# A change to a kernel

A Trainium2 kernel in Tile. Each change is traced through the code before it is run; then its result is given, and at the end why.

## The inputs

From the reference program:

~~~python
D_MODEL = 1024
BATCH = 1
SEQ = 1024
DEPTH = 1
MIX_WIDTH = D_MODEL
HGRN_WIDTH = MIX_WIDTH // 2
HGRN_HEADS = 4
HGRN_HEAD_DIM = HGRN_WIDTH // HGRN_HEADS
CONV_WIDTH = MIX_WIDTH - HGRN_WIDTH
CONV_GROUPS = 8
CONV_K = 3
FFN_CONV_K = 3
D_FF = 2816
CHUNK = 64
EPS = 1e-6
IN_COLS = 4 * HGRN_WIDTH + 3 * CONV_WIDTH
kernel_name = "hgrn2_shortconv_parallel_hybrid"
_drawn_inputs = setup_inputs
def setup_inputs(seed: int = 0) -> dict:
    key = jax.random.key(seed)
    ks = jax.random.split(key, 14)
    f32 = jnp.float32
    def gain(k, shape):
        return 1.0 + 0.05 * jax.random.normal(k, shape, f32)
    return {
        "x": jax.random.normal(ks[0], (BATCH, SEQ, D_MODEL), f32),
        "lb_param": jax.random.normal(ks[1], (DEPTH, HGRN_WIDTH), f32),
        "w_in": jax.random.normal(ks[2], (DEPTH, D_MODEL, IN_COLS), f32) * D_MODEL ** -0.5,
        "w_out": jax.random.normal(ks[3], (DEPTH, MIX_WIDTH, D_MODEL), f32) * MIX_WIDTH ** -0.5,
        "conv_w": jax.random.normal(ks[4], (DEPTH, CONV_K, CONV_WIDTH), f32) * CONV_K ** -0.5,
        "ffn_w_up": jax.random.normal(ks[5], (DEPTH, D_MODEL, 2 * D_FF), f32) * D_MODEL ** -0.5,
        "ffn_conv_w": jax.random.normal(ks[6], (DEPTH, FFN_CONV_K, 2 * D_FF), f32) * FFN_CONV_K ** -0.5,
        "ffn_w_down": jax.random.normal(ks[7], (DEPTH, D_FF, D_MODEL), f32) * D_FF ** -0.5,
        "hgrn_norm_g": gain(ks[8], (DEPTH, HGRN_WIDTH)),
        "pre_mix_g": gain(ks[9], (DEPTH, D_MODEL)),
        "post_mix_g": gain(ks[10], (DEPTH, D_MODEL)),
        "pre_ffn_g": gain(ks[11], (DEPTH, D_MODEL)),
        "post_ffn_g": gain(ks[12], (DEPTH, D_MODEL)),
    }
def setup_inputs(seed=0):
    import zlib
    import numpy as np
    out = dict(_drawn_inputs(seed))
    spreads = {}
    factors = {'hgrn_norm_g': 2.737}
    for name, (base, spread) in spreads.items():
        noise = np.random.default_rng([zlib.crc32(name.encode()), seed]).standard_normal(out[name].shape)
        drawn = base * np.exp(spread * noise) if base else spread * noise
        out[name] = __import__('jax').numpy.asarray(drawn.astype(out[name].dtype))
    for name, factor in factors.items():
        out[name] = (out[name] * factor).astype(out[name].dtype)
    return out
~~~

## The kernel

This version passes the check below. Parts that the changes do not touch are left out, as marked.

~~~python
from collections import deque
from contextlib import ExitStack
import numpy as np
import concourse.bass as bass
import concourse.tile as tile
from concourse import mybir
from concourse._compat import with_exitstack
F32 = mybir.dt.float32
F32R = mybir.dt.float32r
I32 = mybir.dt.int32
U8 = mybir.dt.uint8
AF = mybir.ActivationFunctionType
ALU = mybir.AluOpType
P = 128
D = 1024
T = 1024
TH = 512
NH = 2
KD = D // P
H = 4
C = 128
NC_H = TH // C
FF = 2816
NF = FF // P
NG = NF // 2
KH = KD // 2
EPS = 1e-6
LEVELS = (1, 2, 4, 8, 16, 32, 64)
X = 8 * C
WARM = 9
V_LB, V_HG, V_PRE, V_PREF, V_CONV, V_FCONV = 0, 4, 8, 16, 24, 36
V_N = V_FCONV + 3 * 2 * NF
N_MASK = C + C * len(LEVELS)
@with_exitstack
def decoder_kernel(ctx: ExitStack, tc: tile.TileContext, x, xT, w_sq, w_cv, w_out, w_up, w_dn,
                   vecs, post_g, ident_d, masks_d, out):
    nc = tc.nc
    PSUM = bass.MemoryType.PSUM
    cp = ctx.enter_context(tc.tile_pool(name="const", bufs=1))
    scope1, scope_m, scope_z, scope2 = ExitStack(), ExitStack(), ExitStack(), ExitStack()
    hp = ctx.enter_context(tc.tile_pool(name="halves", bufs=1))
    zp = scope1.enter_context(tc.tile_pool(name="z", bufs=1))
    wp = scope1.enter_context(tc.tile_pool(name="w", bufs=3))
    mp = scope_m.enter_context(tc.tile_pool(name="rows", bufs=1, side="right"))
    zh = scope_z.enter_context(tc.tile_pool(name="z_early", bufs=1, side="right"))
    ap = scope2.enter_context(tc.tile_pool(name="act", bufs=1, side="right"))
    dp = ctx.enter_context(tc.tile_pool(name="scratch", bufs=1, space=bass.MemoryType.DRAM))
    scope_ps = ExitStack()
    ps_mm = scope_ps.enter_context(tc.tile_pool(name="ps_mm", bufs=4, space=PSUM))
    ps_ax = scope_ps.enter_context(tc.tile_pool(name="ps_ax", bufs=4, space=PSUM))
    vec = cp.tile([P, V_N], F32, name="vec")
    ones = cp.tile([P, P], F32, name="ones")
    ident = cp.tile([P, P], F32, name="ident")
    m_diag = zp.tile([P, C], U8, name="m_diag")
    m_lev = zp.tile([P, len(LEVELS), 2, H, 64], U8, name="m_lev")
    conv_halo = zp.tile([P, 4, 2], F32, name="conv_halo")
    warm = cp.tile([P, 1], F32, name="warm")
    nc.scalar.dma_start(vec[:], vecs)
    nc.vector.memset(ones[:], 1.0)
    neg = cp.tile([P, KH], F32, name="neg")
    nc.vector.tensor_scalar(neg[:], vec[:, V_PREF : V_PREF + KH], -1.0, None, ALU.mult)
    nc.scalar.activation(warm[:], ones[:, 0:1], AF.Exp)
    ones_r = zp.tile([P, P], F32R, name="ones_r")
    nc.vector.tensor_copy(ones_r[:], ones[:])
    pw = ps_ax.tile([P, P], F32, tag="ax", name="pw")
    for _ in range(WARM):
        nc.tensor.matmul(pw[:], ones[:], ones[:], start=True, stop=True)
    x1_d = dp.tile([NH, NC_H, P, D], F32, name="x1_d")
    a1_d = dp.tile([P, KD, TH], F32, name="a1_d")
    s_d = dp.tile([P, 7, NG, TH], F32, name="s_d")
    f_d = dp.tile([NF, P, 2, TH], F32, name="f_d")
    def vcol(i):
        return vec[:, i : i + 1]
    def cv(name, dt=F32, shape=(P, TH)):
        return ap.tile(list(shape), dt, tag="cv", bufs=5, name=name)
    def hslot(name):
        return hp.tile([P, TH], F32R, tag="h", bufs=16, name=name)
    def mslot(name):
        return mp.tile([P, D], F32, tag="m", bufs=4, name=name)
    def xslot(name):
        return ap.tile([P, TH], F32, tag="x", bufs=4, name=name)
    smalls = [mp]
    def small(name, n=4):
        return smalls[0].tile([P, n], F32, tag="small", bufs=24, name=name)
    def aux(name, shape=(P, TH)):
        return ps_ax.tile(list(shape), F32, tag="ax", name=name)
    def post_gain(i, pool):
        t = pool.tile([P, D], F32, tag="pg", bufs=1, name=f"pg{i}")
        nc.sync.dma_start(t[:], post_g[i].partition_broadcast(P))
        return t
    def split(src, hi, lo):
        nc.scalar.copy(hi, src)
        nc.vector.tensor_tensor(lo, src, hi.bitcast(F32), ALU.subtract)
    def load_w(src, shape, name, pieces=1, queue=None, gains=None):
        raw = wp.tile(list(shape), F32, tag="wraw", bufs=3, name=f"r_{name}")
        hi = wp.tile(list(shape), F32R, tag="whi", name=f"h_{name}")
        lo = wp.tile(list(shape), F32R, tag="wlo", name=f"l_{name}")
# ... lines 98 to 113 left out
        return hi, lo
    def rstd(ssq, n, name, more=None):
        w = ssq.shape[1]
        t = small(f"rt_{name}", 2 * w)
        r = small(f"rs_{name}", w)
        v, u, y = t[:, :w], t[:, w:], r[:]
        a2 = 8.0 / 3.0
        nc.vector.tensor_scalar(v, ssq, a2**4 / n, a2**4 * EPS, ALU.mult, ALU.add)
        if more is not None:
            nc.vector.scalar_tensor_tensor(v, more, a2**4 / n, v, ALU.mult, ALU.add)
        nc.vector.tensor_scalar(y.bitcast(I32), v.bitcast(I32), -0.5, float(0x5F3759DF), ALU.mult, ALU.add)
        for i in range(2):
            nc.vector.scalar_tensor_tensor(u, y, a2 ** (-2 * i), y, ALU.mult, ALU.mult)
            nc.vector.tensor_tensor(u, u, v, ALU.mult)
            nc.vector.scalar_tensor_tensor(u, u, -10.0 / 3.0, u, ALU.add, ALU.mult)
            nc.vector.scalar_tensor_tensor(y, u, 5.0, y, ALU.add, ALU.mult)
        return r
    fill = deque()
    def tick(n=1):
        for _ in range(n):
            if fill:
                fill.popleft()()
    def mm3_fm(ps, whi, wlo, ahi, alo, first, last, more=False):
        nc.tensor.matmul(ps, whi, ahi, start=first, stop=False, skip_group_check=more)
        nc.tensor.matmul(ps, whi, alo, start=False, stop=False, skip_group_check=more)
        nc.tensor.matmul(ps, wlo, ahi, start=False, stop=last, skip_group_check=more)
    def mm3_tm(ps, ahi, alo, whi, wlo, first, last, more=False):
        nc.tensor.matmul(ps, ahi, whi, start=first, stop=False, skip_group_check=more)
        nc.tensor.matmul(ps, ahi, wlo, start=False, stop=False, skip_group_check=more)
        nc.tensor.matmul(ps, alo, whi, start=False, stop=last, skip_group_check=more)
    def gemm_tile(src, act, name):
        whi, wlo = load_w(src, (P, KD, P), name)
        ps = ps_mm.tile([P, TH], F32, tag="mm", name=f"p_{name}")
        for k in range(KD):
            mm3_fm(ps[:], whi[:, k, :], wlo[:, k, :], act[k][0], act[k][1], k == 0, k == KD - 1)
        return ps
    def gemm_quad(src, act, name, token_major, groups, order=None, pieces=1, rate=1, hooks=None, queue=None,
                  gains=None):
        order = order or list(range(len(act)))
        pss = [ps_mm.tile([P, TH], F32, tag="mm", name=f"p_{name}_{j}") for j in range(4)]
        ws, i0 = {}, 0
        for gi, n in enumerate(groups):
            ks = range(i0, i0 + n)
            for i in ks:
                if i // 2 not in ws:
                    ws[i // 2] = load_w(src[order[i] // 2], (P, 2, TH), f"{name}_{i // 2}", pieces,
                                         queue if i == 0 else None, (gains or {}).get(order[i] // 2))
            for j in range(4):
                for i in ks:
                    whi, wlo = (w[:, i % 2, :] for w in ws[i // 2])
                    js = slice(j * P, (j + 1) * P)
                    ahi, alo = act[order[i]]
                    first, last = i == 0, i == len(act) - 1
                    if token_major:
                        mm3_tm(pss[j][:], ahi[:, js], alo[:, js], whi, wlo, first, last)
                    else:
                        mm3_fm(pss[j][:], whi[:, js], wlo[:, js], ahi, alo, first, last)
                if (i0 + n) % 2 == 0 and j % (4 // rate) == 4 // rate - 1:
                    tick()
            i0 += n
            if hooks and gi in hooks:
                hooks[gi]()
        return pss
    PAIRS = (2, 2, 2, 2)
    def zt(tag, shape, dt=F32, bufs=1, name=None):
        pool = zh if tag in ("S", "F", "UW") else zp
        return pool.tile(list(shape), dt, tag=tag, bufs=bufs, name=name or tag)
    lbt = zp.tile([P, 4, H], F32, name="lbt")
    lbp = vec[:, V_LB : V_LB + H]
    e_, s_, lb, oml = (lbt[:, i, :] for i in range(4))
    nc.vector.tensor_tensor(e_, lbp, lbp, ALU.subtract)
    nc.scalar.activation(e_, e_, AF.Exp)
    nc.vector.reciprocal(s_, e_)
    nc.vector.tensor_tensor(s_, s_, e_, ALU.mult)
    nc.vector.tensor_tensor(lb, s_, s_, ALU.subtract)
    nc.vector.tensor_scalar(oml, lb, -1.0, 1.0, ALU.mult, ALU.add)
    S = zt("S", (P, 2, 8, C))
    nc.gpsimd.memset(S[:], 0.0)
    sums = []
    def make_h(hf):
        act = []
        for k in range(KD):
            xk = xslot(f"xT{hf}_{k}")
            nc.sync.dma_start(xk[:], xT[hf, :, k, :])
            hi, lo = hslot(f"hi{hf}_{k}"), hslot(f"lo{hf}_{k}")
            g = vcol(V_PRE + k)
            nc.scalar.mul(hi[:], xk[:], g)
            nc.vector.scalar_tensor_tensor(lo[:], xk[:], g, hi[:].bitcast(F32), ALU.mult, ALU.subtract)
            act.append((hi[:], lo[:]))
            if hf == 0:
                yield act
                if k == 0:
                    acc = cv("acc")
                    nc.scalar.square(acc[:], xk[:])
                    sums.append(acc)
                else:
                    sq = cv(f"sq_{k}")
                    nc.scalar.square(sq[:], xk[:])
                    nc.vector.tensor_tensor(sums[0][:], sums[0][:], sq[:], ALU.add)
        yield act
    def stats_by_feature():
        pc = aux("pc", (P, NC_H))
        for c in range(NC_H):
            nc.tensor.matmul(pc[:, c : c + 1], sums[0][:, c * C : (c + 1) * C], ones[:, 0:1], start=True, stop=True)
        return rstd(pc[:], D, "x0")
    def stats(hf):
        ssq = small(f"ssx{hf}")
        for c in range(NC_H):
            xc = mslot(f"xs{hf}_{c}")
            nc.sync.dma_start(xc[:], x[hf, c])
            nc.scalar.activation(xc[:], xc[:], AF.Square, accum_out=ssq[:, c : c + 1])
        return rstd(ssq[:], D, f"x{hf}")
    def by_token(hf, r):
        pb = aux(f"pb{hf}", (P, NC_H, C))
        dg = cv(f"dg{hf}", shape=(P, NC_H, C))
        for c in range(NC_H):
            nc.vector.tensor_scalar(dg[:, c, :], ident[:], r[:, c : c + 1], None, ALU.mult)
            nc.tensor.matmul(pb[:, c, :], ones[:], dg[:, c, :], start=True, stop=True)
        rb = zt("rb", (P, TH), name=f"rb{hf}")
        nc.scalar.copy(rb[:], pb.rearrange("p c t -> p (c t)"))
        return rb
    def by_token_through_dram(hf, r):
        rd = dp.tile([NC_H, C], F32, name=f"rd{hf}")
        nc.sync.dma_start(rd.rearrange("c p -> p c"), r[:])
        rb = zt("rb", (P, TH), name=f"rb{hf}")
        nc.sync.dma_start(rb[:], rd.rearrange("c p -> (c p)").partition_broadcast(P))
        return rb
    def for_values(hf, r):
        rq = small(f"rq{hf}")
        nc.gpsimd.tensor_scalar(rq[:], r[:], float(P) ** -0.5, None, ALU.mult)
        return rq
    def evac_f(hf, pss, rb):
        F = zt("F", (P, 2, 8, C), name=f"F{hf}")
        UW = zt("UW", (P, 4, 8, C), name=f"UW{hf}")
        Fv = F.rearrange("p x (g j) t -> p x g j t", j=H)
        kv = UW.rearrange("p (x s) (g j) t -> p x s g j t", x=2, j=H)[:, :, 0]
        for j, ps in enumerate(pss):
            t = cv(f"tf{hf}_{j}")
            nc.vector.tensor_tensor(t[:], ps[:], rb[:], ALU.mult)
            tv = t.rearrange("p (g x t) -> p x g t", g=2, x=2)
            fj, kj = Fv[:, :, :, j, :], kv[:, :, :, j, :]
            nc.scalar.activation(fj, tv, AF.Sigmoid)
            nc.scalar.activation(kj, tv, AF.Sigmoid, scale=-1.0)
            nc.vector.tensor_scalar(fj, fj, oml[:, j : j + 1], lb[:, j : j + 1], ALU.mult, ALU.add)
            nc.vector.tensor_scalar(kj, kj, oml[:, j : j + 1], None, ALU.mult)
        return F, UW
    def evac_q(hf, pss, rb, UW):
        nc.scalar.activation(warm[:], ones[:, 0:1], AF.Silu)
        qv = UW.rearrange("p (x s) (g j) t -> p x s g j t", x=2, j=H)[:, :, 1]
        for j, ps in enumerate(pss):
            t = cv(f"tq{hf}_{j}")
            nc.vector.tensor_tensor(t[:], ps[:], rb[:], ALU.mult)
            nc.scalar.activation(qv[:, :, :, j, :], t.rearrange("p (g x t) -> p x g t", g=2, x=2), AF.Silu)
    def evac_v(hf, pss, rq):
        v = []
        for c, ps in enumerate(pss):
            t = zt("v", (P, TH), bufs=4, name=f"v{hf}_{c}")
            nc.scalar.mul(t[:], ps[:], rq[:, c : c + 1])
            v.append(t)
        return v
    def evac_g(hf, pss, r):
        gg = []
        for c, ps in enumerate(pss):
            t = zt("gg", (P, TH), bufs=4, name=f"gg{hf}_{c}")
            nc.scalar.activation(t[:], ps[:], AF.Silu, scale=r[:, c : c + 1])
            gg.append(t)
        return gg
    def score_steps(hf, F, UW):
        kq = {}
        def products(xi, g):
            gs = slice(g * H, (g + 1) * H)
            p = cv(f"kq{hf}_{xi}_{g}", shape=(P, H, C))
            nc.vector.tensor_tensor(p[:], UW[:, 2 * xi, gs, :], UW[:, 2 * xi + 1, gs, :], ALU.mult)
            hi = cv(f"kqh{hf}_{xi}_{g}", F32R, (P, H, C))
            lo = cv(f"kql{hf}_{xi}_{g}", F32R, (P, H, C))
            split(p[:], hi[:], lo[:])
            kq[xi, g] = hi, lo
        def diag(xi, g):
            gs = slice(g * H, (g + 1) * H)
            hi, lo = kq[xi, g]
            ps = aux(f"sd{hf}_{xi}_{g}", (P, H, C))
            nc.tensor.matmul(ps[:], ones_r[:], hi[:], start=True, stop=False)
            nc.tensor.matmul(ps[:], ones_r[:], lo[:], start=False, stop=True)
            nc.vector.copy_predicated(S[:, xi, gs, :], m_diag[:].unsqueeze(1).to_broadcast([P, H, C]), ps[:])
            if xi == 1:
                q = UW.rearrange("p (x s) g t -> p x s g t", x=2)[:, :, 1, gs, :]
                nc.vector.tensor_tensor(q, q, F[:, :, gs, :], ALU.mult)
        def view(t, width, offset, *dims):
            return bass.AP(tensor=t[:].tensor, offset=offset, ap=[[width, P], *[list(d) for d in dims]])
        lhss = {}
        def prepare(li, g):
            h = LEVELS[li]
            lhs = zt("lhs", (P, H, C), bufs=2, name=f"lhs{hf}_{li}_{g}")
            nc.scalar.copy(lhs.rearrange("p i (b two h) -> p (i b) two h", two=2, h=h),
                           view(UW, 4 * X, g * H * C, (2 * h, H * C // (2 * h)), (3 * X + h, 2), (1, h)))
            lhss[li, g] = lhs
# ... lines 310 to 329 left out
        def chain(*fs):
            def run():
                for f, *args in fs:
                    f(*args)
            return run
# ... lines 335 to 344 left out
    def chunk_steps(hf, F, UW, v, gg, ma):
        ma_hi, ma_lo = ma
        def make(c):
# ... lines 348 to 351 left out
            K, Q = UW[:, 2 * xi], UW[:, 2 * xi + 1]
            hs = [(j, g * H + j, slice(j * C, (j + 1) * C)) for j in range(H)]
            box = {}
            def scores():
                ps = aux(f"so{n}", (P, H, C))
                for j, ph, _ in hs:
                    nc.tensor.transpose(ps[:, j, :], S[:, 1, ph, :], ident[:])
                nc.scalar.copy(S[:, 1, g * H : (g + 1) * H, :], ps[:])
# ... lines 360 to 396 left out
            def finish():
                cs = slice(c * C, (c + 1) * C)
                pt = aux(f"mt{n}", (P, H, C))
                for j, _, js in hs:
                    nc.tensor.transpose(pt[:, j, :], box["mx"][:, js], ident[:])
                nc.scalar.copy(ma_hi[:, :, cs], pt[:])
                nc.vector.tensor_tensor(ma_lo[:, :, cs], pt[:], ma_hi[:, :, cs].bitcast(F32), ALU.subtract)
# ... lines 404 to 406 left out
    def z_conv(hf, act, rb, rates, at_end):
# ... lines 408 to 441 left out
        return res
    def normed(pss, nh, gain, ssq, ms, name):
        for c in range(NC_H):
            if nh == 0:
                ms.append(mslot(f"m_{name}_{c}"))
            ns = slice(nh * TH, (nh + 1) * TH)
            junk = cv(f"jk_{name}_{nh}_{c}")
            nc.scalar.activation(junk[:], pss[c][:], AF.Square, accum_out=ssq[:, 4 * nh + c : 4 * nh + c + 1])
            nc.vector.tensor_tensor(ms[c][:, ns], pss[c][:], gain[:, ns], ALU.mult)
    def out_proj(hf, mix, gain, hooks=None):
        ssq = small(f"ssm{hf}", 8)
        s1 = small(f"s1{hf}", 8)
        ms, rs, xs = [], {}, {}
        def scale():
            with tc.high_priority():
                rs[0] = rstd(ssq[:, 0:4], D, f"m{hf}", ssq[:, 4:8])
        def rows(c):
            xs[c] = []
            for nh in range(2):
                n = f"xr{hf}_{c}_{nh}"
                xs[c].append(xslot(n) if hf == 0 else zt(("v", "gg")[nh], (P, TH), bufs=4, name=n))
                nc.sync.dma_start(xs[c][nh][:], x[hf, c][:, nh * TH : (nh + 1) * TH])
        def residual(c):
            m = ms[c]
            if c not in xs:
                rows(c)
            for nh in range(2):
                ns = slice(nh * TH, (nh + 1) * TH)
                nc.vector.scalar_tensor_tensor(m[:, ns], m[:, ns], rs[0][:, c : c + 1], xs[c][nh][:], ALU.mult, ALU.add)
            nc.sync.dma_start(x1_d[hf, c], m[:])
            for i in range(2):
                junk = cv(f"j1{hf}_{c}_{i}")
                nc.scalar.activation(junk[:], m[:, i * TH : (i + 1) * TH], AF.Square,
                                     accum_out=s1[:, 4 * i + c : 4 * i + c + 1])
        def scale2():
            with tc.high_priority():
                rs[1] = rstd(s1[:, 0:4], D, f"n{hf}", s1[:, 4:8])
        def normalize(c):
            nc.vector.tensor_scalar(ms[c][:], ms[c][:], rs[1][:, c : c + 1], None, ALU.mult)
        for nh in range(2):
            if nh and hf:
                for c in range(NC_H):
                    rows(c)
            pss = gemm_quad(w_out[nh], mix, f"wo{hf}_{nh}", True, (2, 2, 4) if nh and hf else PAIRS, order=[4, 5, 6, 7, 0, 1, 2, 3],
                            gains={i: [vcol(V_HG + 2 * i), vcol(V_HG + 2 * i + 1)] for i in range(2)},
                            hooks=hooks if nh == 0 else None)
            normed(pss, nh, gain, ssq, ms, f"o{hf}")
        fill.extend([scale, *(lambda c=c: residual(c) for c in range(NC_H)), scale2,
                     *(lambda c=c: normalize(c) for c in range(NC_H))])
        return ms
    def transposed(ps, ms, k):
        for c in range(NC_H):
            nc.tensor.transpose(ps[:, c * C : (c + 1) * C], ms[c][:, k * P : (k + 1) * P], ident[:])
        return ps
    def make_a1(ms, act):
        for k in range(KD):
            pv = transposed(aux(f"ht_{k}")[:], ms, k)
            hi, lo = hslot(f"uhi_{k}"), hslot(f"ulo_{k}")
            g = vcol(V_PREF + k)
            raw = cv(f"a1_{k}")
            nc.scalar.mul(hi[:], pv, g)
            nc.scalar.mul(raw[:], pv, g)
            nc.vector.tensor_tensor(lo[:], raw[:], hi[:].bitcast(F32), ALU.subtract)
            nc.sync.dma_start(a1_d[:, k, :], raw[:])
            act.append((hi[:], lo[:]))
    hgen = make_h(0)
    act_a = next(hgen)
    class Lazy:
        def __len__(self):
            return KD
        def __getitem__(self, k):
            while len(act_a) <= k:
                next(hgen)
            return act_a[k]
    first = {}
    def scale_a():
        for _ in hgen:
            pass
        nc.sync.dma_start(ident[:], ident_d)
        with tc.high_priority():
            first["r"] = stats_by_feature()
    def scale_a_rows():
        with tc.high_priority():
            first["rows"] = by_token(0, first["r"])
    pss = gemm_quad(w_sq[0], Lazy(), "f0", False, (1, 1, 1, 1, 1, 1, 1, 1), pieces=2, queue=nc.scalar,
                    hooks={6: scale_a, 7: scale_a_rows})
    r0 = first["r"]
    rb0 = first["rows"]
    rq0 = for_values(0, r0)
    F0, UW0 = evac_f(0, pss, rb0)
    pss = gemm_quad(w_sq[1], act_a, "q0", False, PAIRS)
    evac_q(0, pss, rb0, UW0)
    for i in range(2):
        mf = xslot(f"mf{i}")
        nc.sync.dma_start(mf[:], masks_d[:, i * TH : (i + 1) * TH])
        mv = mf.rearrange("p (l x n) -> p l x n", x=2, n=64)
        if i == 0:
            nc.gpsimd.tensor_copy(m_diag[:], mf[:, 0:C])
        for l in range(1 - i, 4):
            nc.gpsimd.tensor_copy(m_lev[:, 4 * i + l - 1], mv[:, l].unsqueeze(2).to_broadcast([P, 2, H, 64]))
    def mixers(hf, act, F, UW, rb, rq, r, ma, conv_rates, at_end=None):
        fill.extend(score_steps(hf, F, UW))
        v = evac_v(hf, gemm_quad(w_sq[2], act, f"i{hf}", True, PAIRS, rate=2), rq)
        gg = evac_g(hf, gemm_quad(w_sq[3], act, f"g{hf}", True, PAIRS, rate=2), r)
        fill.extend(chunk_steps(hf, F, UW, v, gg, ma))
        mb = z_conv(hf, act, rb, conv_rates, at_end)
        return [(ma[0][:, j, :], ma[1][:, j, :]) for j in range(H)] + mb
    def ma_tiles(hf):
        return [zt(t, (P, H, TH), F32R, name=f"{t}{hf}") for t in ("mah", "mal")]
    act_b = []
    r1 = stats(1)
    mix_a = mixers(0, act_a, F0, UW0, rb0, rq0, r0, ma_tiles(0), (1, 1, 1, 1, 1, 1, 1, 1, 1, 1, 2, 2),
                   at_end=lambda: act_b.extend(list(make_h(1))[-1]))
    rb1 = by_token_through_dram(1, r1)
    rq1 = for_values(1, r1)
    pss = gemm_quad(w_sq[0], act_b, "f1", False, PAIRS)
    tick(len(fill))
    nc.gpsimd.memset(S[:, 1], 0.0)
    F1, UW1 = evac_f(1, pss, rb1)
    gain = post_gain(0, ap)
    x1a = out_proj(0, mix_a, gain)
    evac_q(1, gemm_quad(w_sq[1], act_b, "q1", False, PAIRS, rate=2), rb1, UW1)
    mix_b = mixers(1, act_b, F1, UW1, rb1, rq1, r1, ma_tiles(1), (1, 1, 1, 1, 1, 1, 1, 1, 2, 2, 2, 2))
    a1 = []
    x1b = out_proj(1, mix_b, gain, hooks={0: lambda: make_a1(x1a, a1), 1: lambda: tick(len(fill))})
    a_hi, a_lo = {}, {}
    def take(op, hi, lo):
        a_hi[op], a_lo[op] = hi, lo
    take(1, [a1[k][0] for k in range(KH)], [a1[k][1] for k in range(KH)])
    take(2, [a1[k + KH][0] for k in range(KH)], [a1[k + KH][1] for k in range(KH)])
    def product(ps, w, i, op, first=False):
        hi, lo = w
        for k in range(KH):
            mm3_fm(ps, hi[:, i, k], lo[:, i, k], a_hi[op][k], a_lo[op][k], first and k == 0, k == KH - 1, not first)
    order = [j + s * NG for j in range(NG) for s in range(2)]
    box = [{} for _ in order]
    AHEAD = 8
    ah_w = zh.tile([P, 2, 2, KH, P], F32, tag="F", name="ah_w")
    ah_x = zh.tile([P, 2, 2, 2, KH, P], F32R, tag="UW", name="ah_x")
    ah_f = zh.tile([P, 2, 2, TH], F32, tag="S", name="ah_f")
    def ahead(ns, keep):
        for i, n in enumerate(ns):
            nc.sync.dma_start(ah_w[:, i], w_up[order[n]][:, 0:2])
            split(ah_w[:, i], ah_x[:, i, 0], ah_x[:, i, 1])
        banks = [aux(f"pA{n}") for n in ns]
        to = [keep.get(n, ah_f[:, i]) for i, n in enumerate(ns)]
        for p, op in ((1, 1), (0, 2)):
            for i, n in enumerate(ns):
                product(banks[i][:], (ah_x[:, i, 0], ah_x[:, i, 1]), p, op, p == 1)
                nc.scalar.copy(to[i][:, p], banks[i][:])
                if p == 0 and n not in keep:
                    nc.sync.dma_start(f_d[n], to[i])
    for n in range(1, AHEAD - 1, 2):
        ahead((n, n + 1), {})
    tick(len(fill))
    scope1.close()
    scope_l, scope_a, scope_b = ExitStack(), ExitStack(), ExitStack()
    fp = scope_l.enter_context(tc.tile_pool(name="ffn", bufs=1, reuse_waits="tile"))
    pa, pb = [None], [None]
    def ft(tag, shape, name, bufs=1, dt=F32, pool=None):
        return (pool or fp).tile(list(shape), dt, tag=tag, bufs=bufs, name=name)
    def parts(src, tags, shape, name, bufs=1, pool=None):
        hi = ft(tags[0], shape, f"h{name}", bufs, F32R, pool)
        lo = ft(tags[1], shape, f"l{name}", bufs, F32R, pool)
        split(src, hi[:], lo[:])
        return hi, lo
    def load_up(n):
        w = ft("W", (P, 4, KH, P), f"w{n}", pool=pb[0] if n % 2 else fp)
        nc.sync.dma_start(w[:], w_up[order[n]])
        return w
    def two_banks(pool, name):
        return pool.tile([P, 2, TH], F32, tag="two", name=name)
    def marked(ps):
        nc.tensor.matmul(ps, a_hi[1][0][:, :P], a_hi[1][0], start=True, stop=True)
    def snap(ps, name):
        t = ft("s", (P, TH), name, 4, pool=pa[0])
        nc.scalar.copy(t[:], ps)
        return t
    def head_weights(n):
        b = box[n]
        w = b["w"] = load_up(n)
        b["x"] = parts(w[:, 0:2], ("xh", "xl"), (P, 2, KH, P), f"_x{n}", 2, pb[0])
    def head_1(n):
        b = box[n]
        g = b["g"] = two_banks(ps_g, f"pG{n}")
        product(g[:, 1], b["x"], 1, 1, True)
        nc.scalar.copy(g[:, 0], g[:, 1])
    def head_2(n):
        b = box[n]
        product(b["g"][:, 0], b.pop("x"), 0, 2)
    def take_back(n):
        t = box[n].pop("f", None)
        if t is None:
            t = ft("f", (P, 2, TH), f"f{n}", 2, pool=pb[0])
            nc.sync.dma_start(t[:], f_d[n])
        g = box[n]["g"] = two_banks(ps_g, f"pG{n}")
        if n < 2:
            marked(g[:, 0])
            marked(g[:, 1])
        nc.scalar.copy(g[:], t[:])
    def mid_weights(n):
        b = box[n]
        w = b["w"] = b.get("w") or load_up(n)
        t = ft("T", (P, 3, KH, P), f"t{n}")
        nc.vector.tensor_tensor(t[:, 1:3], w[:, 2:4], w[:, 1:3], ALU.subtract)
        nc.vector.tensor_tensor(t[:, 0], w[:, 3], t[:, 1], ALU.subtract)
        nc.vector.tensor_tensor(w[:, 2], w[:, 0], t[:, 0], ALU.subtract)
        b["t"] = parts(t[:], ("th", "tl"), (P, 3, KH, P), f"_t{n}")
    def mid(n):
        b = box[n]
        a = b["g"][:, 1]
        v = b["v"] = two_banks(ps_v, f"pV{n}")
        if n == 0:
            product(v[:, 1], b["t"], 1, 5, True)
        product(a, b["t"], 0, 6)
        s2 = snap(a, f"s2_{n}")
        if n:
            product(v[:, 1], b["t"], 1, 5, True)
        if n < 2:
            marked(v[:, 0])
        nc.vector.tensor_tensor(v[:, 0], v[:, 1], s2[:], ALU.add)
        product(a, b["t"], 2, 7)
        s3 = snap(a, f"s3_{n}")
        nc.vector.tensor_tensor(v[:, 1], v[:, 1], s3[:], ALU.add)
    def tail_weights(n):
        b = box[n]
        b["y"] = parts(b.pop("w")[:, 2:4], ("bh", "bl"), (P, 2, KH, P), f"_b{n}")
    def conv(ps, a, i):
        c = ps.rearrange("p x t -> p (x t)")
        wc = [vcol(V_FCONV + 3 * i + t) for t in range(3)]
        nc.scalar.mul(a[:], c, wc[2])
        nc.vector.scalar_tensor_tensor(a[:, 1:], c[:, : T - 1], wc[1], a[:, 1:], ALU.mult, ALU.add)
        nc.vector.scalar_tensor_tensor(a[:, 2:], c[:, : T - 2], wc[0], a[:, 2:], ALU.mult, ALU.add)
    def tail_1(n):
        b = box[n]
        product(b["g"][:, 1], b["y"], 0, 4)
        g = b["o"] = ft("ag", (P, T), f"g{n}", 3, pool=pa[0])
        conv(b.pop("g"), g, order[n])
        nc.scalar.activation(g[:], g[:], AF.Silu)
    def tail_2(n):
        b = box[n]
        product(b["v"][:, 0], b.pop("y"), 1, 3)
        v = ft("av", (P, T), f"v{n}", 2, pool=pa[0])
        conv(b.pop("v"), v, NF + order[n])
        g = b["o"]
        nc.vector.tensor_tensor(g[:], g[:], v[:], ALU.mult)
        if n % 2:
            down_operands(n // 2, box[n - 1].pop("o"), b.pop("o"))
    def down_operands(j, g0, g1):
        a11, a21, a12, a22 = g0[:, :TH], g0[:, TH:], g1[:, :TH], g1[:, TH:]
        s = ft("S", (P, 3, TH), f"S{j}", pool=pa[0])
        nc.vector.tensor_tensor(s[:, 0], a21, a22, ALU.add)
        nc.vector.tensor_tensor(a21, a11, a21, ALU.subtract)
        nc.vector.tensor_tensor(s[:, 1], s[:, 0], a11, ALU.subtract)
        nc.vector.tensor_tensor(s[:, 2], a12, s[:, 1], ALU.subtract)
        nc.sync.dma_start(s_d[:, 2:4, j], g1.rearrange("p (x t) -> p x t", x=2))
        nc.sync.dma_start(s_d[:, 0:2, j], g0.rearrange("p (x t) -> p x t", x=2))
        nc.sync.dma_start(s_d[:, 4:7, j], s[:])
    box[0]["f"] = ft("f", (P, 2, TH), "f0")
    mid_weights(0)
    ahead((AHEAD - 1, 0), {0: box[0]["f"]})
    comb = (P, KH, TH)
    hi2, lo2, hi1, lo1, hi7, lo7, hi4, lo4, hi3, lo3 = (
        ft(f"c{i}", comb, f"c{i}", dt=F32R) for i in ("2h", "2l", "1h", "1l", "7h", "7l", "4h", "4l", "3h", "3l"))
    raws = []
    for k in range(KH):
        if k < 2:
            t = ft(("bh", "bl")[k], (P, 2, TH), f"a1r{k}")
            nc.sync.dma_start(t[:], a1_d[:, k::KH])
            raws.append((t[:, 0], t[:, 1]))
        else:
            ts = xslot(f"a1r{k}"), xslot(f"a1r{k + KH}")
            for i in range(2):
                nc.sync.dma_start(ts[i][:], a1_d[:, k + i * KH])
            raws.append((ts[0][:], ts[1][:]))
    for k in range(KH):
        a11, a12 = raws[k]
        q1, q2 = cv(f"q1_{k}"), cv(f"q2_{k}")
        pt = [ps_mm.tile([P, TH], F32, tag="mm", name=f"ht{k + i * KH}") for i in range(2)]
# ... lines 721 to 723 left out
        nc.scalar.mul(q1[:], p21, g21)
        nc.vector.scalar_tensor_tensor(q1[:], p22, g22, q1[:], ALU.mult, ALU.add)
        nc.vector.tensor_tensor(q2[:], q1[:], a11, ALU.subtract)
        nc.scalar.mul(hi4[:, k], p22, g22)
        nc.vector.scalar_tensor_tensor(a11, p21, neg[:, k : k + 1], a11, ALU.mult, ALU.add)
        nc.vector.scalar_tensor_tensor(lo4[:, k], p22, g22, hi4[:, k].bitcast(F32), ALU.mult, ALU.subtract)
        nc.vector.tensor_tensor(a12, a12, q2[:], ALU.subtract)
        split(q2[:], hi2[:, k], lo2[:, k])
        split(q1[:], hi1[:, k], lo1[:, k])
    for op, hi, lo in ((4, hi4, lo4), (5, hi1, lo1), (6, hi2, lo2), (7, hi7, lo7), (3, hi3, lo3)):
        take(op, [hi[:, k] for k in range(KH)], [lo[:, k] for k in range(KH)])
    for k in range(KH):
        split(raws[k][0], hi7[:, k], lo7[:, k])
    for k in range(KH):
        split(raws[k][1], hi3[:, k], lo3[:, k])
    scope2.close()
# ... lines 740 to 742 left out
    pa[0] = scope_a.enter_context(tc.tile_pool(name="ffn_a", bufs=1, side="right", reuse_waits="tile"))
    pb[0] = scope_b.enter_context(tc.tile_pool(name="ffn_b", bufs=1, side="right", reuse_waits="tile"))
    ps_v = ctx.enter_context(tc.tile_pool(name="ps_v", bufs=2, space=PSUM, reuse_waits="tile"))
    ps_g = ctx.enter_context(tc.tile_pool(name="ps_g", bufs=2, space=PSUM, reuse_waits="tile"))
    for n in range(NF + 1):
        last = n == NF
        if n >= AHEAD and not last:
            head_weights(n)
            head_1(n)
        elif n < AHEAD:
            take_back(n)
        if n and not last:
            mid_weights(n)
        if n:
            tail_1(n - 1)
        if n >= AHEAD and not last:
            head_2(n)
        if n:
            tail_2(n - 1)
        if not last:
            mid(n)
            tail_weights(n)
    GR = [(0, 2), (2, 2), (4, 2), (6, 1), (7, 2), (9, 2)]
    S_AT = {1: 0, 7: 1, 2: 2, 4: 3, 5: 4, 6: 5, 3: 6}
    EARLY = 2
    early = []
    with tc.high_priority():
        s = ft("W", (P, 4, TH), "s_early")
        nc.sync.dma_start(s[:], s_d[:, 0, 0:4])
        for gi in range(EARLY):
            w = ft("f", (P, 2, TH), f"b11_early{gi}", 2, pool=pb[0])
            nc.sync.dma_start(w[:], w_dn[0, 0, :, 2 * gi : 2 * gi + 2])
            early.append([])
            for k in range(2):
                t = [hslot(f"{p}_early{gi}_{k}") for p in ("hs", "ls", "hw", "lw")]
                split(s[:, 2 * gi + k], t[0][:], t[1][:])
                split(w[:, k], t[2][:], t[3][:])
                early[gi].append(tuple(p[:] for p in t))
    scope_l.close()
    scope_b.close()
    fp = ctx.enter_context(tc.tile_pool(name="down", bufs=1, reuse_waits="tile"))
    ts = {}
    def raw_w(kh, nh, i, n, name):
        t = ft("wr", (P, 2, TH), name, 5)
        nc.sync.dma_start(t[:, :n], w_dn[kh, nh, :, i : i + n])
        return t
    def t_slot(i, gi, n):
        return ft(f"T{i}_{n}", (P, n, TH), f"T{i}_{gi}", len(GR) - 1 if n == 2 else 1)
    def t_1(gi, n, b11, b12):
        t = ts[1, gi] = t_slot(1, gi, n)
        nc.vector.tensor_tensor(t[:], b12[:, :n], b11[:, :n], ALU.subtract)
    def right_operand(op, gi, i, n):
        nm = f"{op}_{gi}"
        if op == 1:
            b = raw_w(0, 0, i, n, f"b11_{nm}")
            t_1(gi, n, b, raw_w(0, 1, i, n, f"b12_{nm}"))
            return b
        if op == 2:
            b = raw_w(1, 0, i, n, f"b21_{nm}")
            b12 = raw_w(0, 1, i, n, f"b12_{nm}")
            if gi < EARLY:
                t_1(gi, n, raw_w(0, 0, i, n, f"b11_{nm}"), b12)
            b22 = raw_w(1, 1, i, n, f"b22_{nm}")
            t2 = ts[2, gi] = t_slot(2, gi, n)
            t3 = ts[3, gi] = t_slot(3, gi, n)
            nc.vector.tensor_tensor(t2[:], b22[:, :n], ts[1, gi][:], ALU.subtract)
            nc.vector.tensor_tensor(t3[:], b22[:, :n], b12[:, :n], ALU.subtract)
            return b
        if op == 3:
            return raw_w(1, 1, i, n, f"b22_{nm}")
        if op == 4:
            b = raw_w(1, 0, i, n, f"b21_{nm}")
            nc.vector.tensor_tensor(b[:, :n], b[:, :n], ts[2, gi][:, :n], ALU.subtract)
            return b
        return ts[{5: 1, 6: 2, 7: 3}[op], gi]
    def down_granule(op, gi):
        i, n = GR[gi]
        s = ft("sr", (P, 2, TH), f"s{op}_{gi}", 4)
        nc.sync.dma_start(s[:, :n], s_d[:, S_AT[op], i : i + n])
        w = right_operand(op, gi, i, n)
        res = []
        for src, nm in ((s, "s"), (w, "w")):
            hi = ft("hl", (P, 2, TH), f"h{nm}{op}_{gi}", 12, F32R)
            lo = ft("hl", (P, 2, TH), f"l{nm}{op}_{gi}", 12, F32R)
            split(src[:, :n], hi[:, :n], lo[:, :n])
            res.append((hi, lo))
        return [tuple(t[:, k] for pr in res for t in pr) for k in range(n)]
    def down_product(op, pss, first=False, joined=0, made=()):
        runs = [[gi] for gi in range(len(GR) - joined)] + ([list(range(len(GR) - joined, len(GR)))] if joined else [])
        for gis in runs:
            ks = [(gi, k, t) for gi in gis
                  for k, t in enumerate(made[gi] if gi < len(made) else down_granule(op, gi))]
            for cs in ((0, 1), (2, 3)):
                for gi, k, (shi, slo, whi, wlo) in ks:
                    for c in cs:
                        js = slice(c * P, (c + 1) * P)
                        f, l = gi == 0 and k == 0, gi == len(GR) - 1 and k == GR[gi][1] - 1
                        mm3_tm(pss[c], shi[:, js], slo[:, js], whi, wlo, first and f, l, not first)
    def four_banks(name):
        v, g = two_banks(ps_v, f"{name}v"), two_banks(ps_g, f"{name}g")
        return [v[:, 0], v[:, 1], g[:, 0], g[:, 1]]
    def row(name):
        return hp.tile([P, TH], F32, tag="h", bufs=16, name=name)
    def keep(pss, name):
        res = []
        for c in range(NC_H):
            t = row(f"{name}{c}")
            nc.scalar.copy(t[:], pss[c])
            res.append(t)
        return res
    def result(hf, nh, c, ps, more=None):
        ns = slice(nh * TH, (nh + 1) * TH)
        m = ms[hf][c][:, ns]
        sq = ssq[hf][:, 4 * nh + c : 4 * nh + c + 1]
        junk = ft("jk", (P, TH), f"jy{hf}{nh}{c}", pool=dr)
        if more is None:
            nc.scalar.activation(junk[:], ps, AF.Square, accum_out=sq)
            nc.vector.tensor_tensor(m, ps, gain[:, ns], ALU.mult)
        else:
            nc.vector.tensor_tensor(m, ps, more[:], ALU.add)
            nc.scalar.activation(junk[:], m, AF.Square, accum_out=sq)
            nc.vector.tensor_tensor(m, m, gain[:, ns], ALU.mult)
    def finish_rows(hf, cs):
        c0, c1 = cs[0], cs[-1] + 1
        r = rstd(ssq[hf][:, c0:c1], D, f"y{hf}{c0}", ssq[hf][:, 4 + c0 : 4 + c1])
        for c in cs:
            for nh in range(2):
                xk = row(f"xr{hf}{c}{nh}")
                ns = slice(nh * TH, (nh + 1) * TH)
                nc.sync.dma_start(xk[:], x1_d[hf, c][:, ns])
                m = ms[hf][c][:, ns]
                nc.vector.scalar_tensor_tensor(m, m, r[:, c - c0 : c - c0 + 1], xk[:], ALU.mult, ALU.add)
                nc.sync.dma_start(out[hf, c][:, ns], m)
    bx, by = four_banks("pX"), four_banks("pY")
    down_product(1, bx, True, made=early)
    scope_a.close()
    dr = ctx.enter_context(tc.tile_pool(name="down_rows", bufs=1, side="right", reuse_waits="tile"))
    smalls[0] = dr
    gain = post_gain(1, fp)
    ms = [[ft("my", (P, D), f"my{hf}_{c}", 8, pool=dr) for c in range(NC_H)] for hf in range(NH)]
    ssq = [small(f"ssy{hf}", 8) for hf in range(NH)]
    s1 = keep(bx, "ds1_")
    down_product(2, by, True)
    down_product(6, bx)
    for c in range(NC_H):
        result(0, 0, c, by[c], s1[c])
    s2 = keep(bx, "ds2_")
    down_product(7, bx)
    s3 = keep(bx, "ds3_")
    down_product(5, by, True)
    for c in range(NC_H):
        result(1, 1, c, by[c], s3[c])
    down_product(3, by)
    for c in range(NC_H):
        result(0, 1, c, by[c], s2[c])
    down_product(4, bx, joined=3)
    finish_rows(0, range(NC_H))
    for cs in ((0, 1), (2, 3)):
        for c in cs:
            result(1, 0, c, bx[c])
        finish_rows(1, cs)
def _masks():
    m = np.zeros((P, N_MASK), np.float32)
    m[:, :C] = np.eye(C, dtype=np.float32)
    p = np.arange(C)[:, None]
    t = np.arange(C)
    for li, h in enumerate(LEVELS):
        same = p // (2 * h) == t // (2 * h)
        left_p, left_t = (p // h) % 2 == 0, (t // h) % 2 == 0
        o = C + C * li
        m[:, o : o + 64] = (same & left_p)[:, ~left_t]
        m[:, o + 64 : o + C] = (same & ~left_p)[:, left_t]
    return m
def _tiles(w):
    return np.ascontiguousarray(w.reshape(-1, P, w.shape[1] // P, P).transpose(2, 1, 0, 3))
def _quads(w):
    return np.ascontiguousarray(w.reshape(-1, 2, P, w.shape[1] // TH, TH).transpose(3, 0, 2, 1, 4))
def kernel(**inputs):
    import concourse.bacc as _bacc
    from concourse.bass_utils import run_bass_kernel_spmd as _run
    a = {k: np.asarray(v) for k, v in inputs.items()}
    x = np.ascontiguousarray(a["x"][0].reshape(NH, NC_H, C, D))
    xT = np.ascontiguousarray(a["x"][0].reshape(NH, TH, KD, P).transpose(0, 3, 2, 1))
    w_in = _quads(a["w_in"][0])
    w_sq = np.ascontiguousarray(w_in[[1, 0, 2, 3]])
    b_, c_, h_ = (_tiles(a["w_in"][0][:, TH * i : TH * (i + 1)]) for i in (4, 5, 6))
    w_cv = np.ascontiguousarray(np.stack([c_, h_, b_], axis=1).reshape(12, P, KD, P))
    w_up = _tiles(a["ffn_w_up"][0]).reshape(2, NF, P, 2, KH, P)
    w_up = np.ascontiguousarray(np.stack([w_up[0, :, :, 1], w_up[0, :, :, 0], w_up[1, :, :, 0], w_up[1, :, :, 1]], 2))
    w_dn = np.ascontiguousarray(a["ffn_w_down"][0].reshape(2, NG, P, 2, TH).transpose(0, 3, 2, 1, 4))
    def cols(v, n):
        return v.reshape(n, P).T
    def conv_cols(w, n):
        return w.reshape(3, n, P).transpose(2, 1, 0).reshape(P, 3 * n)
# ... lines 937 to 946 left out
    args = [nc.dram_tensor(n, v.shape, mybir.dt.from_np(v.dtype), kind="ExternalInput").ap()
            for n, v in arrays.items()]
    args.append(nc.dram_tensor("out", (NH, NC_H, C, D), F32, kind="ExternalOutput").ap())
# ... lines 950 to 954 left out
~~~

## The check

Each version is built for the chip and then run in the instruction-level simulator with its race detector on. The run must end, and the outputs must be finite and agree with the reference within bounds. A version can fail by a data race, a semaphore race, a deadlock, NaN or inf, wrong values, a read of memory that it has not written, or a refusal by the build. The simulator fills memory that was never written with NaN and refuses most reads of bytes that still belong to an earlier tile. Tile gives a tile its slot at its first write; tiles of one tag take their slots in the order in which the code first writes them, while other ready work may be reordered; a deadlock over slots is found when the kernel is built.

## Change 1, to the kernel above

~~~diff
--- before.py
+++ after.py
@@ -58,7 +58,6 @@
     nc.scalar.dma_start(vec[:], vecs)
     nc.vector.memset(ones[:], 1.0)
     neg = cp.tile([P, KH], F32, name="neg")
-    nc.vector.tensor_scalar(neg[:], vec[:, V_PREF : V_PREF + KH], -1.0, None, ALU.mult)
     nc.scalar.activation(warm[:], ones[:, 0:1], AF.Exp)
     ones_r = zp.tile([P, P], F32R, name="ones_r")
     nc.vector.tensor_copy(ones_r[:], ones[:])
@@ -148,9 +147,10 @@
             mm3_fm(ps[:], whi[:, k, :], wlo[:, k, :], act[k][0], act[k][1], k == 0, k == KD - 1)
         return ps
     def gemm_quad(src, act, name, token_major, groups, order=None, pieces=1, rate=1, hooks=None, queue=None,
-                  gains=None):
+                  gains=None, banks=None):
         order = order or list(range(len(act)))
-        pss = [ps_mm.tile([P, TH], F32, tag="mm", name=f"p_{name}_{j}") for j in range(4)]
+        pss = [banks(f"p_{name}_{j}") if banks else ps_mm.tile([P, TH], F32, tag="mm", name=f"p_{name}_{j}")
+               for j in range(4)]
         ws, i0 = {}, 0
         for gi, n in enumerate(groups):
             ks = range(i0, i0 + n)
@@ -178,15 +178,6 @@
     def zt(tag, shape, dt=F32, bufs=1, name=None):
         pool = zh if tag in ("S", "F", "UW") else zp
         return pool.tile(list(shape), dt, tag=tag, bufs=bufs, name=name or tag)
-    lbt = zp.tile([P, 4, H], F32, name="lbt")
-    lbp = vec[:, V_LB : V_LB + H]
-    e_, s_, lb, oml = (lbt[:, i, :] for i in range(4))
-    nc.vector.tensor_tensor(e_, lbp, lbp, ALU.subtract)
-    nc.scalar.activation(e_, e_, AF.Exp)
-    nc.vector.reciprocal(s_, e_)
-    nc.vector.tensor_tensor(s_, s_, e_, ALU.mult)
-    nc.vector.tensor_tensor(lb, s_, s_, ALU.subtract)
-    nc.vector.tensor_scalar(oml, lb, -1.0, 1.0, ALU.mult, ALU.add)
     S = zt("S", (P, 2, 8, C))
     nc.gpsimd.memset(S[:], 0.0)
     sums = []
@@ -513,6 +504,15 @@
             while len(act_a) <= k:
                 next(hgen)
             return act_a[k]
+    lbt = zp.tile([P, 4, H], F32, name="lbt")
+    lbp = vec[:, V_LB : V_LB + H]
+    e_, s_, lb, oml = (lbt[:, i, :] for i in range(4))
+    nc.vector.tensor_tensor(e_, lbp, lbp, ALU.subtract)
+    nc.scalar.activation(e_, e_, AF.Exp)
+    nc.vector.reciprocal(s_, e_)
+    nc.vector.tensor_tensor(s_, s_, e_, ALU.mult)
+    nc.vector.tensor_tensor(lb, s_, s_, ALU.subtract)
+    nc.vector.tensor_scalar(oml, lb, -1.0, 1.0, ALU.mult, ALU.add)
     first = {}
     def scale_a():
         for _ in hgen:
@@ -521,16 +521,15 @@
         with tc.high_priority():
             first["r"] = stats_by_feature()
     def scale_a_rows():
-        with tc.high_priority():
-            first["rows"] = by_token(0, first["r"])
+        first["rows"] = by_token_through_dram(0, first["r"])
+        first["FU"] = evac_f(0, pss, first["rows"])
     pss = gemm_quad(w_sq[0], Lazy(), "f0", False, (1, 1, 1, 1, 1, 1, 1, 1), pieces=2, queue=nc.scalar,
-                    hooks={6: scale_a, 7: scale_a_rows})
+                    hooks={6: scale_a})
     r0 = first["r"]
-    rb0 = first["rows"]
+    qss = gemm_quad(w_sq[1], act_a, "q0", False, PAIRS, hooks={0: scale_a_rows}, banks=aux)
+    rb0, (F0, UW0) = first["rows"], first["FU"]
     rq0 = for_values(0, r0)
-    F0, UW0 = evac_f(0, pss, rb0)
-    pss = gemm_quad(w_sq[1], act_a, "q0", False, PAIRS)
-    evac_q(0, pss, rb0, UW0)
+    evac_q(0, qss, rb0, UW0)
     for i in range(2):
         mf = xslot(f"mf{i}")
         nc.sync.dma_start(mf[:], masks_d[:, i * TH : (i + 1) * TH])
@@ -576,6 +575,7 @@
     order = [j + s * NG for j in range(NG) for s in range(2)]
     box = [{} for _ in order]
     AHEAD = 8
+    nc.vector.tensor_scalar(neg[:], vec[:, V_PREF : V_PREF + KH], -1.0, None, ALU.mult)
     ah_w = zh.tile([P, 2, 2, KH, P], F32, tag="F", name="ah_w")
     ah_x = zh.tile([P, 2, 2, 2, KH, P], F32R, tag="UW", name="ah_x")
     ah_f = zh.tile([P, 2, 2, TH], F32, tag="S", name="ah_f")
@@ -672,15 +672,17 @@
         nc.scalar.mul(a[:], c, wc[2])
         nc.vector.scalar_tensor_tensor(a[:, 1:], c[:, : T - 1], wc[1], a[:, 1:], ALU.mult, ALU.add)
         nc.vector.scalar_tensor_tensor(a[:, 2:], c[:, : T - 2], wc[0], a[:, 2:], ALU.mult, ALU.add)
-    def tail_1(n):
+    def product_4(n):
+        product(box[n]["g"][:, 1], box[n]["y"], 0, 4)
+    def product_3(n):
+        product(box[n]["v"][:, 0], box[n]["y"], 1, 3)
+    def gate(n):
         b = box[n]
-        product(b["g"][:, 1], b["y"], 0, 4)
         g = b["o"] = ft("ag", (P, T), f"g{n}", 3, pool=pa[0])
         conv(b.pop("g"), g, order[n])
         nc.scalar.activation(g[:], g[:], AF.Silu)
-    def tail_2(n):
+    def value(n):
         b = box[n]
-        product(b["v"][:, 0], b.pop("y"), 1, 3)
         v = ft("av", (P, T), f"v{n}", 2, pool=pa[0])
         conv(b.pop("v"), v, NF + order[n])
         g = b["o"]
@@ -753,12 +755,18 @@
             take_back(n)
         if n and not last:
             mid_weights(n)
-        if n:
-            tail_1(n - 1)
-        if n >= AHEAD and not last:
-            head_2(n)
-        if n:
-            tail_2(n - 1)
+        if n and n < AHEAD:
+            product_3(n - 1)
+            product_4(n - 1)
+            gate(n - 1)
+            value(n - 1)
+        elif n:
+            product_4(n - 1)
+            gate(n - 1)
+            if not last:
+                head_2(n)
+            product_3(n - 1)
+            value(n - 1)
         if not last:
             mid(n)
             tail_weights(n)
@@ -783,7 +791,7 @@
     fp = ctx.enter_context(tc.tile_pool(name="down", bufs=1, reuse_waits="tile"))
     ts = {}
     def raw_w(kh, nh, i, n, name):
-        t = ft("wr", (P, 2, TH), name, 5)
+        t = ft("wr", (P, 2, TH), name, 8)
         nc.sync.dma_start(t[:, :n], w_dn[kh, nh, :, i : i + n])
         return t
     def t_slot(i, gi, n):
@@ -791,22 +799,27 @@
     def t_1(gi, n, b11, b12):
         t = ts[1, gi] = t_slot(1, gi, n)
         nc.vector.tensor_tensor(t[:], b12[:, :n], b11[:, :n], ALU.subtract)
+    def early_t1(gi):
+        i, n = GR[gi]
+        t_1(gi, n, raw_w(0, 0, i, n, f"b11_t{gi}"), raw_w(0, 1, i, n, f"b12_t{gi}"))
     def right_operand(op, gi, i, n):
         nm = f"{op}_{gi}"
         if op == 1:
+            if gi < 2 * EARLY:
+                early_t1(gi - EARLY)
             b = raw_w(0, 0, i, n, f"b11_{nm}")
             t_1(gi, n, b, raw_w(0, 1, i, n, f"b12_{nm}"))
             return b
         if op == 2:
             b = raw_w(1, 0, i, n, f"b21_{nm}")
-            b12 = raw_w(0, 1, i, n, f"b12_{nm}")
-            if gi < EARLY:
-                t_1(gi, n, raw_w(0, 0, i, n, f"b11_{nm}"), b12)
             b22 = raw_w(1, 1, i, n, f"b22_{nm}")
             t2 = ts[2, gi] = t_slot(2, gi, n)
-            t3 = ts[3, gi] = t_slot(3, gi, n)
             nc.vector.tensor_tensor(t2[:], b22[:, :n], ts[1, gi][:], ALU.subtract)
-            nc.vector.tensor_tensor(t3[:], b22[:, :n], b12[:, :n], ALU.subtract)
+            return b
+        if op == 7:
+            b12 = raw_w(0, 1, i, n, f"b12_{nm}")
+            b = raw_w(1, 1, i, n, f"b22_{nm}")
+            nc.vector.tensor_tensor(b[:, :n], b[:, :n], b12[:, :n], ALU.subtract)
             return b
         if op == 3:
             return raw_w(1, 1, i, n, f"b22_{nm}")
@@ -814,10 +827,10 @@
             b = raw_w(1, 0, i, n, f"b21_{nm}")
             nc.vector.tensor_tensor(b[:, :n], b[:, :n], ts[2, gi][:, :n], ALU.subtract)
             return b
-        return ts[{5: 1, 6: 2, 7: 3}[op], gi]
+        return ts[{5: 1, 6: 2}[op], gi]
     def down_granule(op, gi):
         i, n = GR[gi]
-        s = ft("sr", (P, 2, TH), f"s{op}_{gi}", 4)
+        s = ft("sr", (P, 2, TH), f"s{op}_{gi}", 6)
         nc.sync.dma_start(s[:, :n], s_d[:, S_AT[op], i : i + n])
         w = right_operand(op, gi, i, n)
         res = []
@@ -832,7 +845,7 @@
         for gis in runs:
             ks = [(gi, k, t) for gi in gis
                   for k, t in enumerate(made[gi] if gi < len(made) else down_granule(op, gi))]
-            for cs in ((0, 1), (2, 3)):
+            for cs in ((0,), (1,), (2,), (3,)) if len(gis) > 1 else ((0, 1), (2, 3)):
                 for gi, k, (shi, slo, whi, wlo) in ks:
                     for c in cs:
                         js = slice(c * P, (c + 1) * P)
@@ -864,7 +877,7 @@
             nc.vector.tensor_tensor(m, m, gain[:, ns], ALU.mult)
     def finish_rows(hf, cs):
         c0, c1 = cs[0], cs[-1] + 1
-        r = rstd(ssq[hf][:, c0:c1], D, f"y{hf}{c0}", ssq[hf][:, 4 + c0 : 4 + c1])
+        r = rstd(ssq[hf][:, 4 + c0 : 4 + c1], D, f"y{hf}{c0}", ssq[hf][:, c0:c1])
         for c in cs:
             for nh in range(2):
                 xk = row(f"xr{hf}{c}{nh}")
@@ -897,10 +910,9 @@
         result(0, 1, c, by[c], s2[c])
     down_product(4, bx, joined=3)
     finish_rows(0, range(NC_H))
-    for cs in ((0, 1), (2, 3)):
-        for c in cs:
-            result(1, 0, c, bx[c])
-        finish_rows(1, cs)
+    for c in range(NC_H):
+        result(1, 0, c, bx[c])
+        finish_rows(1, [c])
 def _masks():
     m = np.zeros((P, N_MASK), np.float32)
     m[:, :C] = np.eye(C, dtype=np.float32)
~~~

### Trace

1. Hunks in order.
- `neg` write leaves the head; it returns after `AHEAD = 8`.
- `gemm_quad` gains `banks`; its four outputs may come from `aux` (tag "ax", 4 PSUM banks).
- `lbt`, `lb`, `oml` move below `class Lazy`.
- `scale_a_rows` becomes the DRAM form plus `evac_f`, hooked on group 0 of q0; q0 uses `banks=aux` and `qss`.
- `tail_1`/`tail_2` become `product_4`, `product_3`, `gate`, `value`; `y` is no longer popped. The loop order differs for n < 8.
- "wr" goes from 5 to 8, "sr" from 4 to 6, T3 tags vanish; `early_t1` is added; op 7 builds its operand anew.
- Joined matmuls go one bank at a time.
- `rstd` arguments swap in `finish_rows`; the last rows finish singly.

2. `neg`: who writes before the read? The new write reads `vec`, loaded at the start, and precedes `ahead` and the only printed reader, `neg[:, k : k + 1]` in the combine loop. `cp` lasts for the whole kernel. VectorE, SBUF to SBUF, is legal.

3. `lbt`: `evac_f` reads `oml` and `lb` as outer variables. Its first call is now inside q0's hook, after the moved assignments and six instructions. The values are unchanged: e = exp(0) = 1, s = 1, lb = 0, oml = 1.

4. Which banks does the hook evacuate? `scale_a_rows` reads outer `pss`. f0's result is bound to it before q0 starts, and q0's result goes to `qss`, so during the hook `pss` still names f0's four "mm" banks. Inside `gemm_quad` there is a local `pss`, a different variable from the one the hook closes over. `first["FU"]` is a pair (F, UW), unpacked as `rb0, (F0, UW0)`. Nothing inside q0 needs F0.

5. Slots of "ax": users in first-write order are `pw`, `pc`, then q0's four. `pw` ends with the ninth warm matmul. `pc` ends with `rstd`'s first VectorE read. q0 therefore needs the slots of `pw` and `pc` for its third and fourth banks at worst, neither depending on q0. Does the hook want an "ax" tile while q0 holds all four? `by_token_through_dram` uses DRAM and "rb" only; `evac_f` uses "cv", F and UW. `fill` is empty, so `tick()` does nothing. `evac_q(0, qss, ...)` is emitted before `mixers` fills score steps, whose `aux` tiles then get freed slots. gemm i0 takes "mm" banks, freed by `evac_f`. No cycle appears.

6. Is f0 complete when its banks are read? Its last matmul precedes the hook in code, and Tile tracks the read-after-write. While q0 writes "ax" banks, VectorE reads "mm" banks: different banks, so no collision. "cv" has five slots; `acc` ends at the `pc` matmuls and each `t` at its two sigmoids, so evac_f's four and evac_q's four rotate.

7. Statistics path: `r[:]` is [128,4] from `stats_by_feature`; `rd0` is [4,128], written as `c p -> p c`, then broadcast from (c p), giving rb[p, c*128+t] = r[t, c], as `by_token`'s diagonal product gave. The Trainium skill ("DMA: Bandwidth & Descriptors") says two DMAs through one queue are unordered and the second must wait on the first's completion; Tile derives that wait from the DRAM tile `rd`. If rd0 and rd1 share one slot, rd1's write comes after rd0's read and is tracked likewise. `ident` is still loaded in `scale_a`, before its later uses.

8. Is `act_a` complete for q0? Hook 6 still exhausts `hgen`, so all eight pairs exist. The inside of `load_w` is partly left out; q0's call differs in no argument to it.

9. FFN loop, n = 1: `take_back(1)`, `mid_weights(1)`, `product_3(0)` onto v0[:,0], `product_4(0)` onto g0[:,1], `gate(0)`, `value(0)`. v0[:,0] was written by `v[:,1] + s2` after `marked(v[:, 0])`, so its bits are set. The skill's PSUM page says a matmul without first_mm adds where the bit is set, on engine-written data too. g0[:,1] already accumulated ops 6 and 7 in `mid(0)`. The two products touch separate banks, so exchanging them changes no sum.

10. n = 8: `head_weights`, `head_1`, `mid_weights`, `product_4(7)`, `gate(7)`, `head_2(8)`, `product_3(7)`, `value(7)`: the former order. n = 22: `last` skips `head_2`, and the tail runs for 21. `value` reads `b["o"]` written by `gate`. Its odd-n call to `down_operands` pops both.

11. Does unpopped `y` hold "bh"/"bl" (one slot each)? Both readers of y(n-1) come before `tail_weights(n)`. Releases depend on accessors, and `b["t"]` is likewise kept in the dictionary while the one-slot "th"/"tl" turn over. No slot cycle.

12. Down space, per partition. Before: wr 20, T1+T2+T3 66, sr 16, hl 48, pg 4 = 154 KiB. After: wr 32, T1+T2 44, sr 24, hl 48, pg 4 = 152 KiB, or 155648 B against 157696 B. With `dr` (32 + 2 + 0.75) and `halves` 32 plus about 1.75 of constants this is near 220.5 against 222.5 before. The skill gives about 208 usable; the passing total already exceeds that, so the build's limit must admit 222.5 if pools stand whole, and the new total is smaller. If pools grow by use, is op 1 worse? There T2 and pg do not yet count: 126 + ffn_a 34 + 32 + 2 = 194 KiB, under even 208.

13. T1: op 1 calls `down_granule` for gi 2..5 (0 and 1 are `made`). gi = 2 runs `early_t1(0)`, gi = 3 runs `early_t1(1)`; gi = 4, 5 run none. n=2 tiles are gi 0, 1, 2, 4, 5: five for five slots; gi 3 is the sole n=1 tile. All six T1 exist before op 2 reads `ts[1, gi]`. gi = 2 writes four "wr" tiles, within eight; all can retire without later ones.

14. T3: op 7 now loads b12 and b22 and computes b22 - b12 in place, the same operand as former `t3`. For gi 3 only `[:, :1]` is written, and `split` reads `src[:, :n]`. `ts[3,...]` has no reader left; the map keeps 5 to 1 and 6 to 2. Op 4 still finds `ts[2, gi]`, and T2 has five and one slots for as many tiles.

15. Joined op 4: gi 0, 1, 2 run alone, then gi 3, 4, 5 together, 3 x 4 = 12 "hl" tiles in 12 slots, as before. Bank 0 gets k-steps gi3:0, gi4:0,1, gi5:0,1, then bank 1 and so on. All five steps reach each bank; `first` is false for op 4. When `result(1,0,0)` reads bank 0, the PE may be on bank 1, another bank; Tile's bank-level dependencies guard each.

16. `finish_rows(1, [c])`: c0 = c, c1 = c+1, r has one column, index c - c0 = 0. The sum of columns c and 4+c is symmetric under the swap, up to rounding. Column 4+c was written by `result(1,1,c)`, column c by `result(1,0,c)` just before. Small tiles in `dr`: 2 + 2 + 8 = 12 of 24. `row` tiles rotate, each read by one VectorE instruction.

17. Weighing: no fault was found. The riskiest new access is `evac_f` inside q0's hook reading f0's banks while q0 fills all "ax" banks; it is closed by `qss = gemm_quad(...)`, which leaves `pss` on f0, and by a hook that takes no `aux` tile. The down pool's space shrinks in total. The forecast is that the version passes, with small residual doubt over space layout and left-out lines.

Verdict before the run: it passes the check (chance of passing: 90 in 100).

### Result

The version passed the check. It also gave the right result on a Trainium2 chip.

## Why change 1 passed

A near version deadlocked:

~~~text
DeadlockException: Deadlock detected!
Tile pr0_1_1208 (needed by I-1209, InstMemset from kernel.py::412) is waiting for a slot of tag 'pr' of pool 'z' (bufs=1); all of that tag's slots are held by pr0_0_1077.
Tile hi1_0_1614 (needed by I-1616, InstActivation from kernel.py::191) is waiting for a slot of tag 'h' of pool 'halves' (bufs=16); all of that tag's slots are held by hi0_0_115, hi0_1_155, hi0_2_185, hi0_3_206, hi0_4_236, hi0_5_257, hi0_6_287, hi0_7_308, lo0_0_116, lo0_1_156, lo0_2_186, lo0_3_207, lo0_4_237, lo0_5_258, lo0_6_288, lo0_7_309.
[cut]
~~~

From that version to this one:

~~~diff
--- before.py
+++ after.py
@@ -522,6 +522,5 @@
             first["r"] = stats_by_feature()
     def scale_a_rows():
-        with tc.high_priority():
-            first["rows"] = by_token(0, first["r"])
+        first["rows"] = by_token_through_dram(0, first["r"])
         first["FU"] = evac_f(0, pss, first["rows"])
     pss = gemm_quad(w_sq[0], Lazy(), "f0", False, (1, 1, 1, 1, 1, 1, 1, 1), pieces=2, queue=nc.scalar,
~~~

The riskiest place is the hook inside q0. With `banks=aux`, q0's four outputs fill all four slots of tag "ax", and they are freed only by `evac_q(0, qss, rb0, UW0)`, which reads `rb0`.

The passing version makes `rb0` with `first["rows"] = by_token_through_dram(0, first["r"])`, which needs a DRAM tile and "rb" but no "ax" tile. `evac_f` then reads f0's "mm" banks, since the outer `pss` still names them.

The near version calls `by_token` in that hook. Its `pb = aux(...)` is first written after q0's four banks, so it waits for one of them; that bank waits for `evac_q`, which waits for `rb0`, which is copied from `pb0`. Tiles of one tag get slots in first-write order, so `tc.high_priority()` cannot help. This rule is the check's stated Tile behaviour.

The printed part of the message names only waits on "pr" and "h", and is cut. They are likely downstream of the "ax" cycle, since that call and its `tc.high_priority()` block are all that differ. In the kernel before the change `by_token` was safe: q0 used "mm", so "ax" had free slots.

The trace in hindsight. Step 5 decided it: it counted q0's four "ax" tiles, asked whether the hook wants another, and closed this with `by_token_through_dram`. Step 4 rightly settled that `pss` in the hook is f0's. Step 12's 154 and 152 KiB recount correctly, but its limit rests on a guess about how pools are laid out; the pass settles that the build accepts the space. Step 8 rests on left-out lines of `load_w`. The result also agrees with step 11 on the unpopped `y` and with step 13 on the "wr" and T1 slots.

To carry over. When a matrix product's outputs move to a pool whose slots they fill completely, check every hook run before their evacuation for a tile of that same tag, above all one on which the evacuation itself depends.
